# A change to a kernel

A Trainium2 kernel in raw Bass. Each change is traced through the code before it is run; then its result is given, and at the end why.

## The inputs

From the reference program:

~~~python
D_MODEL = 1024
BATCH = 1
SEQ = 1024
DEPTH = 2
GRID_W = 64
CTX_LEN = 256
EPS = 1e-6
NEG = -1e30
Q_BLOCK = 128
ROPE_DIM = 64
ROPE_THETA = 10000.0
A_HEADS = 8
A_KV_HEADS = 2
A_HEAD_DIM = ROPE_DIM
A_WINDOW = 128
B_HEADS = 4
B_HEAD_DIM = ROPE_DIM
C_HEADS = 4
C_Q_RANK = 256
C_KV_RANK = 128
C_NOPE_DIM = 128
C_ROPE_DIM = ROPE_DIM
C_V_DIM = 128
D_HEADS = 8
D_HEAD_DIM = 64
D_WIN_ROWS = 8
D_WIN_COLS = 16
MIX_EVEN = A_HEADS * A_HEAD_DIM + B_HEADS * 2 * B_HEAD_DIM
MIX_ODD = C_HEADS * C_V_DIM + D_HEADS * D_HEAD_DIM
EVEN_SPLITS = (A_HEADS * A_HEAD_DIM, A_KV_HEADS * A_HEAD_DIM, A_KV_HEADS * A_HEAD_DIM, B_HEADS * 2 * B_HEAD_DIM, B_HEADS * 2 * B_HEAD_DIM, B_HEADS * 2 * B_HEAD_DIM, MIX_EVEN)
ODD_SPLITS = (C_Q_RANK, C_KV_RANK, C_ROPE_DIM, D_HEADS * D_HEAD_DIM, D_HEADS * D_HEAD_DIM, D_HEADS * D_HEAD_DIM, MIX_ODD)
IN_EVEN = sum(EVEN_SPLITS)
IN_ODD = sum(ODD_SPLITS)
DEPTH_2 = 1
PLE_DIM = 256
HEAD_DIM = 64
ATTN_WIDTH = D_MODEL // 2
SSM_GROUP = 16
def setup_inputs(seed=0):
    out = dict(first_inputs(seed))
    for name, value in second_inputs(seed + 1).items():
        if name != "x":
            out[name + "_2"] = value
    return out
def setup_inputs(seed=0):
    import zlib
    import numpy as np
    out = dict(_drawn_inputs(seed))
    spreads = {}
    factors = {'ev_norm_g': 8.0,
     'ev_b_ada': 3.395,
     'ev_a_sink': 8.0,
     'ev_b_lambda': 8.0,
     'ev_b_subln_g': 8.0,
     'od_norm_g': 8.0,
     'od_b_ada': 4.978,
     'od_c_q_norm_g': 8.0,
     'od_c_kv_norm_g': 8.0,
     'od_d_rpb': 8.0,
     'final_norm_g': 3.056,
     'mix_norm_2': 8.0,
     'q_norm_2': 8.0,
     'k_norm_2': 8.0,
     'lambda_re_2': 64.0,
     'lambda_im_2': 55.016,
     'log_dt_2': 57.976,
     'b_re_2': 64.0,
     'b_im_2': 64.0,
     'c_re_2': 64.0,
     'c_im_2': 64.0,
     'b_glu_2': 40.836,
     'ple_norm_2': 64.0,
     'p_2': 2.893,
     'w_ple_gate_2': 4.329,
     'w_ple_proj_2': 2.895}
    for name, (base, spread) in spreads.items():
        noise = np.random.default_rng([zlib.crc32(name.encode()), seed]).standard_normal(out[name].shape)
        drawn = base * np.exp(spread * noise) if base else spread * noise
        out[name] = jnp.asarray(drawn.astype(out[name].dtype))
    for name, factor in factors.items():
        out[name] = (out[name] * factor).astype(out[name].dtype)
    return out
~~~

## The kernel

This version passes the check below. Parts that the changes do not touch are left out, as marked.

~~~python
import math
from contextlib import ExitStack
import numpy as np
import concourse.bass as bass
from concourse import mybir
F32 = mybir.dt.float32
ACT = mybir.ActivationFunctionType
ALU = mybir.AluOpType
AX_X = mybir.AxisListType.X
P = 128
D = 1024
KC = D // P
S = 1024
L = 256
NT = S // P
NTC = (S + L) // P
EPS = 1e-6
MASKED = -3e30
HD = 64
# ... lines 20 to 26 left out
def shape_constants():
# ... lines 28 to 39 left out
    mult = dilated_multiplicity(delta)
# ... lines 41 to 47 left out
    add = lambda ok: np.where(ok, 0.0, MASKED)
# ... lines 49 to 61 left out
class Ring:
# ... lines 63 to 79 left out
    def written(self, ins):
        ins.then_inc(self.full, 1)
    def consumed(self, ins, f):
        ins.then_inc(self.drained[self.side[f]], 1)
def build(nc, io, out):
    x, ctx_in = io["x"][0], io["ctx"][0]
    ctx = ExitStack()
    with ctx:
        def sb(name, n, dt=F32):
            return ctx.enter_context(nc.sbuf_tensor(name, [P, n], dt))
        def sem(name):
            return ctx.enter_context(nc.semaphore(name))
        dram = lambda name, shape: nc.dram_tensor(name, shape, F32, kind="Internal").ap()
# ... lines 93 to 95 left out
        y_even = dram("y_even", [S + L, D])
# ... lines 97 to 109 left out
        RP = sb("RP", 7168)
        RX = sb("RX", 3 * 1024)
        RS = sb("RS", 4 * 512)
# ... lines 113 to 118 left out
        gate = sb("gate", 2 * D)
# ... lines 120 to 136 left out
        s_dve = sem("dve_step")
# ... lines 138 to 142 left out
        s_sq = sem("square_sums_ready")
        s_var = sem("variance_ready")
        s_rstd = sem("rstd_ready")
        s_xn = sem("normed_tile_ready")
# ... lines 147 to 152 stand in the diff
        s_rope = sem("column_rotations_loaded")
        s_raw = sem("rpb_rows_loaded")
        s_table = sem("bias_tables_step")
# ... lines 156 to 159 left out
        s_ot = sem("pair_outputs_copied")
        s_rec = sem("pair_reciprocals_ready")
        s_mix = sem("combined_probabilities_ready")
# ... lines 163 to 210 left out
        diff_norm = cols(40)
        lam = cols(4)
        epsc = cols(1)
# ... lines 214 to 217 left out
        mix = cols(2)
        sums = cols(4).rearrange("p (i l) -> p i l", i=2)
# ... lines 220 to 266 left out
        def plan_groups(tiles, gain, modulated, by_columns=False):
# ... lines 268 to 270 left out
                g = {"tiles": tiles[at:at + n], "first": xn_count[0] + at, "after": None, "gain": gain, "mod": modulated,
                     "j": 1 if tiles[at] >= NT else 0, "by_columns": by_columns, "fills": [None] * KC, "planned": 0, "side": None}
# ... lines 273 to 290 left out
            r = {"kind": "norm", "tiles": [{"t": t, "x": new_x(), "rq": new_rms(), "xn": xn_count[0] + i}
                                           for i, t in enumerate(tiles)], "groups": gs, "jobs": jobs}
# ... lines 293 to 297 left out
        def plan_proj(src, k, ncols, kind, tiles, dst, side="dve", turns=0, lhs=None, gain=None, y=None, turned_by=None,
                      back=False, hooks=None, jobs={}, needs={}):
            n = new_weights(src, k, ncols)
            r = {"kind": kind, "w": n, "dst": dst, "turns": turns, "lhs": lhs or "h", "gain": gain, "y": y, "tiles": [],
                 "back": back}
# ... lines 303 to 316 left out
                r["tiles"].append(j)
# ... lines 318 to 339 left out
        def plan_pairs(kind, pairs, scale, asides=()):
# ... lines 341 to 355 left out
                cuts = list(range(len(tiles) % 4 if kind == "diff" else 0, len(tiles), 4))
# ... lines 357 to 402 left out
        def plan_out(w_out, tiles, yT, src, dst, kind, gain, modulated, schedule, gated_here=False):
            ws = [new_weights(kview(w_out[:, 512 * j:512 * j + 512]), KC, 512) for j in range(2)]
            gs = plan_groups(tiles, gain, modulated, kind == "gated")
            r = {"kind": kind, "w": ws, "yT": yT, "src": src, "dst": dst, "tiles": [], "groups": gs, "gated_here": gated_here,
                 "jobs": planned([(place, gs[g], n) for place, g, n in schedule])}
            for i, t in enumerate(tiles):
                r["tiles"].append({"t": t, "m": [None, None], "x": new_x(), "xn": xn_count[0] + i, "rq": new_rms(),
                                   "rq2": new_rms() if kind == "final" else None, "at": i, "turned": None})
# ... lines 411 to 415 left out
                r["tiles"][0]["turned"] = [turn.new("dve"), turn.new("act")]
            for i, c in r["order"]:
                if gated_here and c == 0 and i + 1 < len(tiles):
                    r["tiles"][i + 1]["turned"] = [turn.new("dve"), turn.new("act")]
                r["tiles"][i]["m"][c] = weights[ws[c]]["last"] = main.new("dve")
# ... lines 421 to 423 left out
        stages = []
        with_ctx, tokens = list(range(NTC)), list(range(NT))
# ... lines 426 to 436 left out
        stages += [plan_proj(kview(we[:, 0:512]), KC, 512, "rope", with_ctx, qaT, turns=4,
                             jobs=turns_a, needs={0: gs[0], 4: gs[1], 8: gs[2]}),
                   plan_proj(kview(we[:, 512:768]), KC, 256, "kv_window", with_ctx, (kaT, va), turns=2)]
        mask_window = RM[:, 0:384]
        def full_pieces(k0, w):
            return [{"at": at, "k0": k0 + at, "w": min(512, w - at), "add": None} for at in range(0, w, 512)]
        def short_first(k0, w):
            cuts = [0] + list(range(w % 512, w + 1, 512))
            return [{"at": a, "k0": k0 + a, "w": b - a, "add": None} for a, b in zip(cuts, cuts[1:]) if b > a]
        def banded_pieces(t, mask):
            lo, hi = max(t - 1, 0), min(t + 2, NT)
            local = [{"at": 0, "k0": lo * P, "w": (hi - lo) * P, "add": mask(t, lo, hi)}] if t < NT else []
            at = sum(pc["w"] for pc in local)
            tiles = (list(range(lo, hi)) if t < NT else []) + list(range(NT, NTC))
            return local + [{"at": at, "k0": S, "w": L, "add": None}], tiles
        pairs = []
        for t in with_ctx:
            for hp in range(4):
                pieces, tiles = banded_pieces(t, lambda t, lo, hi: mask_window[:, (lo - t + 1) * P:(hi - t + 1) * P])
                pairs.append({"t": t, "hp": hp, "first": hp == 0, "last": hp == 3, "pieces": pieces, "key_tiles": tiles,
                              "qk": [[(qaT[64 * a:64 * a + 64, hp, t * P:(t + 1) * P], kaT[64 * a:64 * a + 64, hp // 2, :])
                                      for a in range(2)]],
                              "v": va, "vc": [64 * (hp // 2)] * 2, "y": 128 * hp, "to": y_even[t * P:(t + 1) * P, 0:512]})
        stages.append(plan_pairs("window", pairs, HD ** -0.5, [even_rows]))
        qbT, kbT, vb = q_view(0, 4, 1280), q_view(5120, 4, 1280), q_view(10240, 10, 512)
        stages += [plan_proj(kview(we[:, 768:1280]), KC, 512, "rope", with_ctx, qbT, turns=4),
                   plan_proj(kview(we[:, 1280:1792]), KC, 512, "rope", with_ctx, kbT, turns=4),
                   plan_proj(kview(we[:, 1792:2304]), KC, 512, "copy", with_ctx, vb, side="act")]
        pairs = []
        for t in with_ctx:
            k0 = 0 if t < NT else S
            for h in range(4):
                pairs.append({"t": t, "hp": h, "first": h == 0, "last": h == 3, "pieces": short_first(k0, S + L - k0),
                              "key_tiles": list(range(k0 // P, NTC)),
                              "qk": [[(qbT[b:b + 64, h, t * P:(t + 1) * P], kbT[b:b + 64, h, :]) for b in (0, 64)]],
                              "v": vb, "vc": [128 * h], "y": 128 * h, "to": y_even[t * P:(t + 1) * P, 512:1024]})
        att_diff = plan_pairs("diff", pairs, HD ** -0.5, [odd_cols])
        stages.append(att_diff)
# ... lines 475 to 481 stand in the diff
        out_even = stages[-1]
        wo = io["od_w_in"][0]
        qnT, knT, vm, kpT = q_view(0, 4, 1024), q_view(4096, 4, 1280), q_view(9216, 10, 512), RQ[:, 14336:15616]
        qpT = RX[:, 0:2048].rearrange("p (a b) -> p a b", a=2)
        cqT = RP[:, 0:2048].rearrange("p (a b) -> p a b", a=2)
        ckvT = RP[:, 2048:3328].rearrange("p (a b) -> p a b", a=1)
# ... lines 488 to 490 left out
        stages.append(plan_proj(kview(wo[:, 0:448]), KC, 448, "latent_in", with_ctx, (cqT, ckvT, kpT), turns=4,
# ... lines 492 to 497 left out
        stages.append(plan_proj(kview(wkvb), 1, 1024, "copy", with_ctx, vm, side="act", lhs="ckv"))
        pairs = []
        for t in tokens:
            for hp in range(2):
                pairs.append({"t": t, "hp": hp, "first": hp == 0, "last": hp == 1, "pieces": full_pieces(0, S + L),
                              "key_tiles": list(range(NTC)),
                              "qk": [[(qnT[:, 2 * hp + a, t * P:(t + 1) * P], knT[:, 2 * hp + a, :]) for a in range(2)],
                                     [(qpT[64 * a:64 * a + 64, hp, t * P:(t + 1) * P], kpT[64 * a:64 * a + 64, :])
                                      for a in range(2)]],
                              "v": vm, "vc": [256 * hp, 256 * hp + 128], "y": 256 * hp, "to": y_odd[t * P:(t + 1) * P, 0:512]})
# ... lines 508 to 512 left out
        stages.append(plan_proj(kview(wo[:, 1472:1984]), KC, 512, "copy", with_ctx, vd, side="act"))
# ... lines 514 to 521 left out
        pairs = []
        for hp in range(4):
# ... lines 524 to 552 left out
        pairs = []
# ... lines 554 to 595 left out
        ple = {"kind": "ple", "w": [], "tiles": []}
# ... lines 597 to 602 left out
            ple["tiles"].append({"t": t, "m": fills, "x": new_x(), "jobs": [turns_ple.get((t, c), []) for c in range(2)],
                                 "needs": {0: gs[0], 4: gs[1]}.get(t)})
            for jobs in ple["tiles"][-1]["jobs"]:
# ... lines 606 to 610 left out
        block = ctx.enter_context(nc.Block())
        def xn_slot(i):
            return RP[:, (i % 7) * 1024:(i % 7 + 1) * 1024]
# ... lines 614 to 617 left out
        temp = RS[:, 1536:2048]
        def pair_slot(st, u, lane):
            kind = st["kind"]
            i = 2 * (u["at"] % (2 if kind == "latent" else 3)) + lane
            if kind in ("window", "grid"):
                return RP[:, 848 * i:848 * i + 848]
            return RP[:, 1280 * i:1280 * i + 1280] if i < 4 else RX[:, 1280 * (i - 4):1280 * (i - 3)]
# ... lines 625 to 627 left out
        pad_zero = RM[:, 384:756]
        p_nat = RQ[:, 8192:10240].rearrange("p (t c) -> p t c", t=8)
        w_proj = RQ[:, 10240:12288].rearrange("p (k c) -> p k c", k=2)
# ... lines 631 to 637 stand in the diff
                if s["kind"] in ("gated", "final", "plain"):
                    for j in s["tiles"]:
                        n[j["x"] % 3] += 16
                if s is stage:
                    break
            return n
        def y_blocks_until(stage):
            n = [0, 0]
            for s in stages:
                for u in s.get("pairs", []):
                    if u["last"]:
                        n[u["block"] % 2] += 16
                if s is stage:
# ... lines 651 to 653 left out
        last_norm = all_stages[1]["tiles"][-1]["xn"]
        gates_even_last = [s for s in all_stages if s["kind"] == "gate"][1]["tiles"][-1]["f"]
        row_m = RM[:, 0:1024]
        bank_o = psum[:, 7, :]
        def pair_turned(c):
            return RP[:, 5120 + c % 4 * 512:5632 + c % 4 * 512]
        def pair_out(g):
            return RS[:, 768 + P * (g % 2):768 + P * (g % 2) + P]
        def pair_block(st, b):
            if st["kind"] == "grid":
                return RQ[:, 14336 + 1024 * (b % 2):15360 + 1024 * (b % 2)]
            return YR[:, (b % 2) * 512:(b % 2 + 1) * 512]
        def normed_out(g, k, src):
            t0, n = g["tiles"][0] * P, len(g["tiles"]) * P
# ... lines 668 to 728 left out
        def _(gp):
# ... lines 730 to 743 left out
                    turn.wait_full(gp, out_mix["tiles"][i - 3]["turned"][1])
# ... lines 745 to 753 left out
            for st in stages:
                k = st["kind"]
                if k == "norm":
                    for j in st["tiles"]:
# ... lines 758 to 772 left out
                elif k == "ssm_prep":
                    turn.wait_drained(gp, prep["wt"][-1])
                    gp.dma_start(end_weights, RP[:, 0:4096]).then_inc(s_kept[0], 16)
                    gp.wait_ge(s_ca, 1)
                    gp.dma_start(out_weights[0], RQ[:, 8192:10496]).then_inc(s_kept[1], 16)
                    gp.dma_start(out_weights[1], RP[:, 4096:6400]).then_inc(s_kept[1], 16)
# ... lines 779 to 781 left out
                    gp.dma_start(rotations, RP[:, 0:4096]).then_inc(s_kept[3], 16)
                elif k in PAIRS:
# ... lines 784 to 787 left out
                        gp.wait_ge(s_xn, out_odd["tiles"][-1]["xn"] + 1)
# ... lines 789 to 793 left out
                    def table_step(ins):
                        tables[0] += 1
                        ins.then_inc(s_table, 1)
                        return tables[0]
                    def build_tables(hp):
                        gp.wait_ge(s_raw, 256 * (hp + 1))
                        if hp >= 2:
                            main.wait_drained(gp, ps[8 * (hp - 2) + 7]["pieces"][-1]["m"][1])
                        gp.wait_ge(s_table, table_step(gp.tensor_scalar(rpb_rows, rpb_rows, HD ** 0.5, None, ALU.mult)))
# ... lines 803 to 813 left out
                    def sink_columns(u):
# ... lines 815 to 818 left out
                        slots = RP[:, 0:6 * 848].rearrange("p (s c) -> p s c", s=6)
                        gp.tensor_scalar(slots[:, 2 * (u["at"] % 3):2 * (u["at"] % 3) + 2, u["w"]],
                                         sink[:, 2 * u["hp"]:2 * u["hp"] + 2], 1.0, None, ALU.mult).then_inc(s_sink, 1)
# ... lines 822 to 833 left out
                    for u in ps:
# ... lines 835 to 838 left out
                        if k == "grid" and u["hp"] + 2 < 4:
                            load_rpb(u["hp"] + 2)
                        b = u["block"]
                        src = pair_block(st, b)
                        if k in HALVES:
                            main.wait_drained(gp, u["back"])
                        else:
                            gp.wait_ge(s_ot, u["g"] + 1)
# ... lines 847 to 850 left out
                        if k == "grid" and u["hp"] + 2 < 4:
                            build_tables(u["hp"] + 2)
                    for i in range(2):
# ... lines 854 to 860 stand in the diff
                            gp.wait_ge(s_stage, y_stage_of[g - 4] + 1)
                        t = j["t"]
                        gp.dma_start(RP[:, 512 * (g % 4):512 * (g % 4) + 512],
                                     st["y"][0][t * P:(t + 1) * P, st["y"][1]:st["y"][1] + 512]).then_inc(s_yload[g % 4], 16)
                elif k in ("gated", "final", "plain"):
# ... lines 866 to 868 left out
                    def src_of(j):
                        t = j["t"]
                        if st["src"] is not None:
# ... lines 872 to 880 left out
                    ts = st["tiles"]
# ... lines 882 to 909 left out
                elif k == "ssm":
# ... lines 911 to 916 left out
                    gp.memset(RP[:, 0:4096], 0.0).then_inc(s_loc0, 1)
# ... lines 918 to 937 left out
                    load_y_and_gate(out_mix["tiles"][0])
                    gp.dma_start(p_nat, io["p_2"][0, 0].rearrange("(t p) c -> p t c", p=P)).then_inc(s_p, 16)
                    store_gate(st["gates"][12])
                    for j in out_mix["tiles"][1:3]:
# ... lines 942 to 946 left out
                    ts = st["tiles"]
                    for j, mixed in zip(ts[:2], out_mix["tiles"][5:7]):
# ... lines 949 to 959 left out
        def _(pe):
# ... lines 961 to 975 left out
                    for i in range(len(g["tiles"])):
# ... lines 977 to 1065 left out
            for si, st in enumerate(stages):
# ... lines 1067 to 1075 left out
                    ts = st["tiles"]
# ... lines 1077 to 1082 left out
                                last = pe.transpose(turn.bank(f)[:, b * P:(b + 1) * P], y_tile(j["at"])[:, c0:c0 + P], ident[:, :])
# ... lines 1084 to 1125 left out
                    for j in st["tiles"]:
# ... lines 1127 to 1153 left out
                        fs = [(main, st["tiles"][-1]["m"])]
# ... lines 1155 to 1160 left out
                elif k in PAIRS:
# ... lines 1162 to 1177 left out
                    def turn_chunk(u, ch):
                        if k == "diff":
                            pe.wait_ge(s_mix, u["at"] + 1)
# ... lines 1181 to 1183 left out
                        for i, (lane, at, _) in enumerate(ch["tiles"]):
# ... lines 1185 to 1187 left out
                    def pair_values(u, chunks):
                        settle(copied)
                        pe.wait_ge(s_ot, u["g"])
# ... lines 1191 to 1193 left out
                            for i, (lane, at, kt) in enumerate(ch["tiles"]):
# ... lines 1195 to 1204 left out
                    def turn_back(u):
                        pe.wait_ge(s_ot, u["g"] + 1)
# ... lines 1207 to 1333 left out
                    for j in st["tiles"]:
# ... lines 1335 to 1358 left out
        def vector_ssm_prep(dve, st, step, sig, drained, mark):
            tt, ts, stt = dve.tensor_tensor, dve.tensor_scalar, dve.scalar_tensor_tensor
# ... lines 1361 to 1461 left out
        def vector_ssm(dve, st, step, sig, drained, fence, mark):
            tt, ts, stt = dve.tensor_tensor, dve.tensor_scalar, dve.scalar_tensor_tensor
# ... lines 1464 to 1512 left out
        def _(dve):
            made, latest = {}, [None]
            def sig(ins, s, first=0):
                made[s.name] = made.get(s.name, first) + 1
                ins.then_inc(s, 1)
                latest[0] = (s, made[s.name])
            def fence():
                if latest[0]:
                    dve.wait_ge(*latest[0])
            def step(ins):
                sig(ins, s_dve)
                fence()
# ... lines 1525 to 1527 left out
            def drained(ring, ins, f):
                sig(ins, ring.drained["dve"])
            tt, ts, stt = dve.tensor_tensor, dve.tensor_scalar, dve.scalar_tensor_tensor
# ... lines 1531 to 1547 left out
            def rope(ps, heads, st_out, t, f=None):
# ... lines 1549 to 1559 left out
                else:
                    drained(main, last, f)
                    fence()
                return tt(st_out, st_out, temp[:, 0:64 * heads], ALU.add)
            def normed_groups(jobs):
                for g, k in jobs:
# ... lines 1566 to 1568 left out
                    n = len(g["tiles"]) * P
# ... lines 1570 to 1572 left out
                    if g["mod"]:
                        last = ts(o, src, sclc[:, g["j"], k:k + 1], modc[:, k, g["j"]:g["j"] + 1], ALU.mult, ALU.add)
                    else:
                        last = ts(o, src, ngain[g["gain"]][:, k:k + 1], None, ALU.mult)
                    drained(turn, last, f)
            def turned(st, j):
# ... lines 1579 to 1589 left out
                if st["gain"] == "subln":
                    last = ts(o, src, subg, None, ALU.mult)
                else:
                    last = dve.tensor_copy(o, src)
                drained(turn, last, j["f"])
# ... lines 1595 to 1600 stand in the diff
                    f = step["fill"]
                    main.wait_full(dve, f)
                    drained(main, dve.tensor_copy(mod_part(c), main.bank(f)), f)
                if not step["turned"]:
                    return
                if a["part"] == "cols":
# ... lines 1607 to 1611 left out
                    last = tt(modc[:, 4 * c - 4:4 * c, :], main.bank(f)[:, 0:8].rearrange("p (b j) -> p b j", j=2),
                              bada[layer][:, 4 * c - 4:4 * c].unsqueeze(2).broadcast_to([P, 4, 2]), ALU.add)
# ... lines 1614 to 1617 left out
                    for j in range(2):
                        last = stt(sclc[:, j, :], modc[:, 8:16, j], 1.0, ngain[layer], ALU.add, ALU.mult)
                    sig(last, s_mod)
                else:
                    if c == 1:
                        dve.wait_ge(s_bada, 16 * (layer + 1))
                    for j, f in enumerate(step["turned"]):
                        main.wait_full(dve, f)
                        last = tt(gate[:, j * D + 512 * c - 512:j * D + 512 * c], main.bank(f),
                                  bada_row[layer][:, 512 * c - 512:512 * c], ALU.add)
# ... lines 1628 to 1633 left out
            y_g = [0]
            unturned = None
            for si, st in enumerate(stages):
                k = st["kind"]
                if k == "norm":
                    for i, j in enumerate(st["tiles"]):
                        dve.wait_ge(s_rstd, j["rq"] + 1)
# ... lines 1641 to 1648 left out
                elif k in ("gated", "final", "plain"):
# ... lines 1650 to 1658 left out
                        drained(turn, dve.tensor_copy(product_turned(j["at"])[:, 0:4, :].rearrange("p k t -> p (k t)"), turn.bank(f)), f)
                    ts_ = st["tiles"]
# ... lines 1661 to 1664 left out
                    for i, c in st["order"]:
# ... lines 1666 to 1676 left out
                        if k == "plain":
                            drained(main, tt(xt[:, sl], main.bank(f), xt[:, sl], ALU.add), f)
                        else:
                            g0 = D if j["t"] >= NT else 0
                            drained(main, tt(temp, main.bank(f), gate[:, g0 + 512 * c:g0 + 512 * c + 512], ALU.mult), f)
                            main.wait_drained(dve, f)
                            step(tt(xt[:, sl], xt[:, sl], temp, ALU.add))
# ... lines 1684 to 1688 left out
                        if k == "final":
                            mark(s_sq2)
                            dve.wait_ge(s_rstd, j["rq"] + 1)
                            step(stt(xt, xt, rstd[:, j["rq"] % 8, 0:1], row_m, ALU.mult, ALU.mult))
                        mark(s_res)
                        normed_groups(st["jobs"].get((i, c), []))
                        rq = j["rq2"] if k == "final" else j["rq"]
                        dve.wait_ge(s_rstd, rq + 1)
                        sig(ts(xn_slot(j["xn"]), xt, rstd[:, rq % 8, 0:1], None, ALU.mult), s_xn)
# ... lines 1698 to 1703 left out
                elif k in PROJ:
                    if k == "latent_in":
                        dve.wait_ge(s_rope, 32)
                    for j in st["tiles"]:
                        f, t = j["m"], j["t"]
                        if k in ("copy", "ssm_in"):
                            unturned = None
                            continue
# ... lines 1712 to 1727 stand in the diff
                            main.wait_full(dve, f)
                            stage_free(j["st"])
                            bank = main.bank(f)
                            if k == "rope" or k == "rope_part":
                                n = 512 if k == "rope" else 256
                                if t < NT:
                                    last = rope(bank[:, 0:n], n // 64, so[:, 0:n], t, f)
                                    sig(last, s_stage)
                                else:
                                    drained(main, dve.tensor_copy(so[:, 0:n], bank[:, 0:n]), f)
                                    mark(s_stage)
                            elif k == "kv_window":
                                kd = so[:, 0:256].rearrange("p (v d c) -> p v d c", v=2, d=2)
                                if t < NT:
                                    step(rope(bank[:, 0:128], 2, so[:, 256:384], t))
                                else:
                                    step(dve.tensor_copy(so[:, 256:384], bank[:, 0:128]))
                                drained(main, dve.tensor_copy(st["dst"][1][:, t, :], bank[:, 128:256]), f)
                                for d in range(2):
                                    last = dve.tensor_copy(kd[:, :, d, :], so[:, 256:384].rearrange("p (v c) -> p v c", v=2))
                                sig(last, s_stage)
                            elif k == "latent_in":
                                rs = j["rq"] % 8
                                step(dve.tensor_copy(so[:, 0:384], bank[:, 0:384]))
                                dve.tensor_tensor_reduce(temp[:, 0:256], so[:, 0:256], so[:, 0:256], 1.0 / 256, 0.0,
                                                         ALU.mult, ALU.add, ssq[:, rs, 0:1])
                                sig(dve.tensor_tensor_reduce(temp[:, 256:384], so[:, 256:384], so[:, 256:384], 1.0 / 128, 0.0,
                                                             ALU.mult, ALU.add, ssq[:, rs, 1:2]), s_sq)
                                if t < NT:
                                    step(rope(bank[:, 384:448], 1, so[:, 384:448], t, f))
                                else:
                                    drained(main, dve.tensor_copy(so[:, 384:448], bank[:, 384:448]), f)
                                    fence()
                                dve.tensor_copy(so[:, 448:512], so[:, 384:448])
                                dve.wait_ge(s_rstd, j["rq"] + 1)
                                ts(so[:, 0:256], so[:, 0:256], rstd[:, rs, 0:1], None, ALU.mult)
                                sig(ts(so[:, 256:384], so[:, 256:384], rstd[:, rs, 1:2], None, ALU.mult), s_stage)
                            elif k == "qknorm":
# ... lines 1766 to 1768 left out
                                drained(main, dve.tensor_copy(so, bank), f)
# ... lines 1770 to 1773 left out
                                dve.wait_ge(s_rstd, j["rq"] + 1)
# ... lines 1775 to 1783 left out
                elif k in PAIRS:
                    ps = st["pairs"]
                    scale = st["scale"]
# ... lines 1787 to 1794 left out
                    def minima(u, lane, c):
# ... lines 1796 to 1798 left out
                        if k == "grid" and u["first"] and c == 0:
                            dve.wait_ge(s_tables, u["hp"] + 1)
                        slots = 2 if k == "latent" else 3
                        if u["at"] >= slots and c == 0:
                            if k == "diff" and lane:
                                dve.wait_ge(s_mix, u["at"] - 2)
                            for ft in ps[u["at"] - slots]["turned"][lane]:
                                turn.wait_full(dve, ft)
                        add = pc["add"][lane] if k == "grid" and pc["add"] is not None else pc["add"]
                        if add is None:
                            add = zero.broadcast_to([P, pc["w"]])
# ... lines 1810 to 1812 left out
                        elif k == "window":
                            start = sink[:, 2 * u["hp"] + lane:2 * u["hp"] + lane + 1]
# ... lines 1815 to 1817 left out
                        drained(main, dve.tensor_tensor_reduce(
                            pair_slot(st, u, lane)[:, pc["at"]:pc["at"] + pc["w"]], main.bank(f)[:, 0:pc["w"]], add,
                            -scale, start, ALU.add, ALU.min, mins[:, at, lane, c:c + 1]), f)
# ... lines 1821 to 1825 left out
                            if ch["c"] >= 4:
                                dve.wait_ge(s_chunk, ch["c"] - 3)
                            n = len(ch["tiles"]) * P
                            drained(turn, dve.tensor_copy(pair_turned(ch["c"])[:, 0:n], turn.bank(ch["f"])[:, 0:n]), ch["f"])
                    def divide(u):
                        at = u["at"] % 2
                        dve.wait_ge(s_pexp, 2 * u["g"] + 2)
                        r = recips[:, u["at"] % 3, :]
                        if u["at"] >= 3:
                            if k in HALVES:
                                main.wait_drained(dve, ps[u["at"] - 3]["back"])
                            else:
                                dve.wait_ge(s_ot, u["g"] - 2)
                        sig(dve.reciprocal(r, sums[:, at, :]), s_rec)
                        if k != "diff":
                            return
                        dve.wait_ge(s_rec, u["g"] + 1)
                        step(ts(mix[:, at:at + 1], r[:, 1:2], sums[:, at, 0:1], lam[:, 3:4], ALU.mult, ALU.mult))
# ... lines 1844 to 1858 stand in the diff
                        if k == "latent":
                            dve.wait_ge(s_chunk, u["turns"][-1]["c"] + 1)
                            o = pair_block(st, u["block"])[:, u["y"]:u["y"] + 2 * P].rearrange("p (l c) -> p l c", l=2)
                            r = recips[:, u["at"] % 3, :].unsqueeze(2).broadcast_to([P, 2, P])
                            sig(tt(o, bank_o[:, 0:2 * P].rearrange("p (l c) -> p l c", l=2), r, ALU.mult), s_ot, att_latent["pairs"][0]["g"])
                            return
                        main.wait_full(dve, u["back"])
                        o = pair_block(st, u["block"])[:, u["y"]:u["y"] + P].rearrange("p (l c) -> p l c", l=2)
                        r = recips[:, u["at"] % 3, :].unsqueeze(2).broadcast_to([P, 2, HD])
                        drained(main, tt(o, main.bank(u["back"])[:, 0:P].rearrange("p (l c) -> p l c", l=2), r, ALU.mult), u["back"])
# ... lines 1869 to 1872 left out
                    if k == "diff":
                        for u in ps[:2]:
                            diff_minima(u)
                        divide(ps[0])
                        for i, u in enumerate(ps):
                            for ahead in ps[i + 2:i + 3]:
# ... lines 1879 to 1889 stand in the diff
                            minima(ps[0], lane, c)
                    for i, u in enumerate(ps):
                        before = ps[i - 1] if i else None
# ... lines 1893 to 1907 left out
                        if nxt and nxt["aside"]:
                            if k == "latent" and before:
                                pair_y(before)
# ... lines 1911 to 1913 left out
                        if before and not (k == "latent" and nxt and nxt["aside"]):
                            pair_y(before)
                    turned_chunks(ps[-1], ps[-1]["turns"][2:])
                    pair_y(ps[-1])
                elif k == "ssm_prep":
                    vector_ssm_prep(dve, st, step, sig, drained, mark)
                elif k == "ssm":
                    vector_ssm(dve, st, step, sig, drained, fence, mark)
                elif k == "ple":
                    for i, j in enumerate(st["tiles"]):
                        xt = x_slot(j["x"])
                        dve.wait_ge(s_x[j["x"] % 3], 16 * (j["x"] // 3 + 1))
                        for c, (fg, fp) in enumerate(j["m"]):
                            so = stage_slot(ple_n)
# ... lines 1928 to 1930 left out
                            drained(main, tt(so, main.bank(fp), so, ALU.mult), fp)
# ... lines 1932 to 1935 left out
        def _(act):
            steps = [0]
            def step(ins):
                steps[0] += 1
                ins.then_inc(s_act, 1)
                act.wait_ge(s_act, steps[0])
            fn = act.activation
            def inverse_rms(rq, n, scale=1.0):
                step(fn(rstd[:, rq % 8, 0:n], ssq[:, rq % 8, 0:n], ACT.Ln, bias=epsc, scale=scale))
                fn(rstd[:, rq % 8, 0:n], rstd[:, rq % 8, 0:n], ACT.Exp, scale=-0.5).then_inc(s_rstd, 1)
# ... lines 1946 to 1949 left out
            def normed_groups(jobs):
                for g, k in jobs:
# ... lines 1952 to 1954 left out
                    n = len(g["tiles"]) * P
# ... lines 1956 to 1958 left out
                    if g["mod"]:
                        last = fn(o, src, ACT.Identity, scale=sclc[:, g["j"], k:k + 1],
                                  bias=modc[:, k, g["j"]:g["j"] + 1])
# ... lines 1962 to 1996 left out
            sq_index = {}
            for st in stages:
                for j in st.get("tiles", []) if st["kind"] in ("latent_in", "qknorm") else []:
# ... lines 2000 to 2027 left out
            fn(lam[:, 0:2], lam[:, 0:2], ACT.Exp).then_inc(s_lam, 1)
# ... lines 2029 to 2033 left out
            for si, st in enumerate(stages):
# ... lines 2035 to 2040 left out
                    for i, j in enumerate(st["tiles"]):
# ... lines 2042 to 2047 left out
                elif k in ("gated", "final", "plain"):
# ... lines 2049 to 2055 left out
                        product_out(st["tiles"][0])
                    for i, c in st["order"]:
                        j = st["tiles"][i]
                        if st["gated_here"] and c == 0 and i + 1 < len(st["tiles"]):
                            product_out(st["tiles"][i + 1])
# ... lines 2061 to 2071 left out
                        rq = j["rq2"] if k == "final" else j["rq"]
# ... lines 2073 to 2080 left out
                elif k in PROJ:
# ... lines 2082 to 2087 left out
                    for j in st["tiles"]:
                        f, t = j["m"], j["t"]
                        if k == "copy":
                            main.wait_full(act, f)
                            n = st["dst"].shape[2]
                            main.consumed(fn(st["dst"][:, t, :], main.bank(f)[:, 0:n], ACT.Copy), f)
                        elif k == "ssm_in":
                            main.wait_full(act, f)
                            main.consumed(fn(st["dst"][:, :, t, :], main.bank(f).rearrange("p (g c) -> p g c", g=32), ACT.Copy), f)
                        elif k == "gate":
                            main.wait_full(act, f)
                            stage_free(j["st"])
                            main.consumed(fn(stage_slot(j["st"]), main.bank(f), ACT.Silu), f)
                        elif k == "latent_in":
                            act.wait_ge(s_sq, sq_index[j["rq"]])
                            inverse_rms(j["rq"], 2)
                        elif k == "qknorm":
                            act.wait_ge(s_sq, sq_index[j["rq"]])
                            inverse_rms(j["rq"], 8)
                        if j["hook"] == "toeplitz":
                            for i, ft in enumerate(prep["tt"]):
                                main.wait_full(act, ft)
                                main.consumed(fn(toeplitz_rows[:, 8 * (i // 2) + i % 2:8 * (i // 2) + 8:2, :],
                                                 main.bank(ft)[0:16, :].rearrange("p (g m) -> p g m", g=4), ACT.Copy), ft)
                        if j["hook"] == "end":
                            for q, ft in enumerate(prep["wt"]):
                                turn.wait_full(act, ft)
                                turn.consumed(fn(end_turned[:, 2 * q:2 * q + 2, :, :].rearrange("p r j n -> p (r j n)"),
                                                 turn.bank(ft), ACT.Copy), ft)
                        if unturned is not None and turn.side[unturned[1]["f"]] == "act":
# ... lines 2118 to 2123 stand in the diff
                        unturned = None
                elif k in PAIRS:
                    ps = st["pairs"]
                    def exponential(u, lane):
# ... lines 2128 to 2133 left out
                        pr = pair_slot(st, u, lane)[:, 0:w]
                        n = len(u["pieces"])
                        fn(pr, pr, ACT.Exp, bias=mins[:, at, lane, n - 1:n], scale=-1.0,
                           accum_out=sums[:, at, lane:lane + 1]).then_inc(s_pexp, 1)
                    def turned_chunks(u, chunks):
                        for ch in chunks:
# ... lines 2140 to 2144 left out
                            n = len(ch["tiles"]) * P
                            turn.consumed(fn(pair_turned(ch["c"])[:, 0:n], turn.bank(ch["f"])[:, 0:n], ACT.Copy), ch["f"])
                    def pair_outputs(u):
                        if k == "latent":
                            return
                        act.wait_ge(s_chunk, u["turns"][-1]["c"] + 1)
                        if k == "diff":
                            if u["first"] and u["block"] >= 2:
                                act.wait_ge(s_ystore[u["block"] % 2], 16 * (u["block"] // 2))
                            fn(pair_block(st, u["block"])[:, u["y"]:u["y"] + P], bank_o[:, 0:P], ACT.Copy,
                               scale=recips[:, u["at"] % 3, 0:1]).then_inc(s_ot, 1)
                            return
                        if u["at"] >= 2:
                            main.wait_full(act, ps[u["at"] - 2]["back"])
                        fn(pair_out(u["g"]), bank_o[:, 0:P], ACT.Copy).then_inc(s_ot, 1)
                    if k == "diff":
                        for lane in (1, 0):
                            exponential(ps[0], lane)
                        for i, u in enumerate(ps):
                            if i + 1 < len(ps):
                                for lane in (1, 0):
                                    exponential(ps[i + 1], lane)
                            turned_chunks(u, u["turns"][:2])
                            if i:
# ... lines 2169 to 2177 stand in the diff
                    for i, u in enumerate(ps):
                        before = ps[i - 1] if i else None
                        nxt = ps[i + 1] if i + 1 < len(ps) else None
# ... lines 2181 to 2192 left out
                elif k == "ssm_prep":
                    act.wait_ge(s_param, 16 * N_PARAM)
                    fn(sp16[3], ldt, ACT.Exp).then_inc(s_a, 1)
                    act.wait_ge(s_d, 1)
                    fn(sp16[10], sp16[4], ACT.Exp)
                    fn(sp16[11], sp16[4], ACT.Exp, scale=8.0)
                    fn(sp16[12], sp16[7], ACT.Sin)
                    fn(sp16[13], sp16[9], ACT.Sin).then_inc(s_a, 1)
                elif k == "ssm":
                    for q, f in enumerate(st["ut"]):
                        turn.wait_full(act, f)
                        turn.consumed(fn(uT[:, 4 * q:4 * q + 4, :], turn.bank(f).rearrange("p (g m) -> p g m", g=4), ACT.Copy), f)
                    def gate_out():
# ... lines 2206 to 2210 left out
                        main.consumed(fn(stage_slot(n), main.bank(e["m"]), ACT.Silu), e["m"])
# ... lines 2212 to 2224 left out
                    for s, f in enumerate(st["glu"]):
                        main.wait_drained(act, f)
                        fn(glu_slot(s), glu_slot(s), ACT.Sigmoid).then_inc(s_a, 1)
# ... lines 2228 to 2236 left out
                    for j in st["tiles"]:
# ... lines 2238 to 2257 left out
~~~

## The check

Each version is built for the chip and then run in the instruction-level simulator with its race detector on. The run must end, and the outputs must be finite and agree with the reference within bounds. A version can fail by a data race, a semaphore race, a deadlock, NaN or inf, wrong values, a read of memory that it has not written, or a refusal by the build. The simulator fills memory that was never written with NaN and refuses most reads of bytes that still belong to an earlier tile.

## Change 1, to the kernel above

~~~diff
--- before.py
+++ after.py
@@ -147,6 +147,7 @@
         s_res = sem("residual_tile_ready")
         s_stage = sem("stage_ready")
         s_ystore = [sem("y_block0_stored"), sem("y_block1_stored")]
+        s_diff_y = sem("diff_blocks_loaded")
         s_yload = [sem(f"y_stage{i}_loaded") for i in range(4)]
         s_silu = sem("silu_ready")
         s_mask = sem("masks_loaded")
@@ -475,7 +476,8 @@
         yT = q_view(0, 8, 1280)
         stages += [plan_proj(kview(we[:, 2304 + 512 * j:2816 + 512 * j]), KC, 512, "gate", with_ctx, yT[:, 4 * j:4 * j + 4, :],
                              side="act", turns=4, turned_by="both",
-                             y=(y_even, 512 * j), gain=(None, "subln")[j]) for j in range(2)]
+                             y=((y_even, 0), None)[j], gain=(None, "subln")[j]) for j in range(2)]
+        gate_even = stages[-2:]
         first_group = [((4, 1), 0, 2), ((5, 0), 0, 2), ((5, 1), 0, 2), ((6, 0), 0, 2)]
         stages.append(plan_out(io["ev_w_out"][0], with_ctx, yT, None, x_mid, "gated", 1, True,
                                first_group + [((9, 0), 1, 3), ((8, 1), 1, 3), ((9, 1), 1, 2)]))
@@ -631,7 +633,8 @@
         pT = [RQ[:, 3072:4096], RQ[:, 12288:13312]]
         PAIRS = HALVES + ("diff", "latent")
         PROJ = ("rope", "kv_window", "copy", "gate", "latent_in", "rope_part", "qknorm", "ssm_in")
-        y_stage_of = [j["st"] for s in stages if s["kind"] == "gate" for j in s["tiles"]]
+        y_stage_of = [j["st"] for s in stages if s["kind"] == "gate" and s["y"] for j in s["tiles"]]
+        diff_y = RP[:, 2048:7168].rearrange("p (t c) -> p t c", t=NTC)
         def stored_until(stage):
             n = [0, 0, 0]
             for s in stages:
@@ -854,7 +857,10 @@
                         if y_stored[i]:
                             gp.wait_ge(s_ystore[i], y_stored[i])
                 elif k == "gate":
-                    for j in st["tiles"]:
+                    if st is gate_even[0]:
+                        for t in with_ctx:
+                            gp.dma_start(diff_y[:, t, :], y_even[t * P:(t + 1) * P, 512:1024]).then_inc(s_diff_y, 16)
+                    for j in st["tiles"] if st["y"] else ():
                         g = y_loaded[0]
                         y_loaded[0] += 1
                         if g >= 4:
@@ -1595,6 +1601,14 @@
             def stage_free(st_i):
                 if st_i >= 3:
                     turn.wait_full(dve, stage_fill[st_i - 3])
+            def diff_squares(t):
+                dve.wait_ge(s_diff_y, 16 * NTC)
+                fence()
+                for h in range(4):
+                    y = diff_y[:, t, P * h:P * h + P]
+                    ins = dve.tensor_tensor_reduce(temp[:, P * h:P * h + P], y, y, 1.0 / 128, 0.0, ALU.mult, ALU.add,
+                                                   diff_norm[:, 4 * t + h:4 * t + h + 1])
+                    sig(ins, s_sq if 4 * t + h == 39 else s_dve)
             def modulation(a, c):
                 layer, step = a["layer"], a["steps"][c]
                 if step["n"] is not None:
@@ -1712,16 +1726,19 @@
                         so = stage_slot(j["st"])
                         if k == "gate":
                             main.wait_drained(dve, f)
-                            dve.wait_ge(s_yload[y_g[0] % 4], 16 * (y_g[0] // 4 + 1))
-                            y = RP[:, 512 * (y_g[0] % 4):512 * (y_g[0] % 4) + 512]
-                            y_g[0] += 1
                             if st["gain"] is None:
+                                dve.wait_ge(s_yload[y_g[0] % 4], 16 * (y_g[0] // 4 + 1))
+                                y = RP[:, 512 * (y_g[0] % 4):512 * (y_g[0] % 4) + 512]
+                                y_g[0] += 1
                                 sig(tt(so, so, y, ALU.mult), s_stage)
+                                if st is gate_even[0] and 3 <= t < 8:
+                                    diff_squares(2 * t - 6)
+                                    diff_squares(2 * t - 5)
                             else:
                                 dve.wait_ge(s_rstd, att_diff["pairs"][-1]["rq"] + 1)
                                 for h in range(4):
                                     hs = slice(P * h, P * h + P)
-                                    last = stt(so[:, hs], y[:, hs], diff_norm[:, 4 * t + h:4 * t + h + 1], so[:, hs],
+                                    last = stt(so[:, hs], diff_y[:, t, hs], diff_norm[:, 4 * t + h:4 * t + h + 1], so[:, hs],
                                                ALU.mult, ALU.mult)
                                 sig(last, s_stage)
                         else:
@@ -1844,15 +1861,6 @@
                         p0, p1 = pair_slot(st, u, 0)[:, 0:u["w"]], pair_slot(st, u, 1)[:, 0:u["w"]]
                         sig(stt(p0, p1, mix[:, at:at + 1], p0, ALU.mult, ALU.add), s_mix)
                     def pair_y(u):
-                        if k == "diff":
-                            dve.wait_ge(s_ot, u["g"] + 1)
-                            y = pair_block(st, u["block"])[:, u["y"]:u["y"] + P]
-                            i = u["hp"]
-                            n = 4 * u["t"] + i
-                            ins = dve.tensor_tensor_reduce(temp[:, P * i:P * i + P], y, y, 1.0 / 128, 0.0, ALU.mult, ALU.add,
-                                                           diff_norm[:, n:n + 1])
-                            sig(ins, s_sq if u["rq"] is not None else s_dve)
-                            return
                         if u["first"] and u["block"] >= 2:
                             dve.wait_ge(s_ystore[u["block"] % 2], 16 * (u["block"] // 2))
                         dve.wait_ge(s_rec, u["g"] + 1)
@@ -1879,11 +1887,8 @@
                                 diff_minima(ahead)
                             for ahead in ps[i + 1:i + 2]:
                                 divide(ahead)
-                            if i:
-                                pair_y(ps[i - 1])
                             if u["aside"]:
                                 modulation(*u["aside"])
-                        pair_y(ps[-1])
                         continue
                     for c in range(len(ps[0]["pieces"])):
                         for lane in range(2):
@@ -2118,6 +2123,11 @@
                             turned(*unturned)
                         unturned = (st, j) if st["turns"] else None
                         normed_groups(j["jobs"])
+                    if st is gate_even[0]:
+                        act.preload_act_table_set("natural_log_exp_and_others")
+                        act.wait_ge(s_sq, sq_index[att_diff["pairs"][-1]["rq"]])
+                        step(fn(diff_norm, diff_norm, ACT.Ln, bias=epsc))
+                        fn(diff_norm, diff_norm, ACT.Exp, scale=-0.5).then_inc(s_rstd, 1)
                     if unturned is not None and stages[si + 1]["kind"] not in PROJ:
                         if turn.side[unturned[1]["f"]] == "act":
                             turned(*unturned)
@@ -2169,9 +2179,6 @@
                                 pair_outputs(ps[i - 1])
                             turned_chunks(u, u["turns"][2:])
                         pair_outputs(ps[-1])
-                        act.wait_ge(s_sq, sq_index[ps[-1]["rq"]])
-                        step(fn(diff_norm, diff_norm, ACT.Ln, bias=epsc))
-                        fn(diff_norm, diff_norm, ACT.Exp, scale=-0.5).then_inc(s_rstd, 1)
                         continue
                     for lane in range(2):
                         exponential(ps[0], lane)
~~~

### Trace

1. Hunks in order.
- New semaphore `s_diff_y`.
- The even gates: gate 0 keeps `y=(y_even, 0)`, gate 1 gets `None`; `gate_even` names both.
- `y_stage_of` skips gates without `y`; `diff_y` is `RP[:, 2048:7168]`, viewed as 10 by 512.
- Pool queue: ten loads into `diff_y` at gate 0; y-stage loads only where `st["y"]`.
- New `diff_squares(t)`: writes `temp` and `diff_norm`, signals `s_dve` or `s_sq`.
- Vector gate body: `s_yload` and `y_g` only for gain `None`; squares at 3 <= t < 8; the subln branch reads `diff_y`.
- `pair_y` loses its diff branch, and both diff call sites go.
- ScalarE: Ln and Exp of `diff_norm` move from the end of diff to the end of gate 0, after a table preload.

2. Names and space. `gate_even = stages[-2:]` follows `stages +=` of exactly two gates. Columns 2048..7167 of RP are 5120 = 10*512, and RP has 7168. The y slots `RP[:, 512 * (g % 4):...]` end at 2048, so the two regions do not overlap. No SBUF is added. `sb` makes all 128 partitions, and the loads are [128, 512] fp32 on both sides.

3. Do the ten loads overwrite live diff data? Diff pair slots are RP 0..5119 (i < 4) and RX; `pair_turned` is RP 5120..7167, so every byte was used. Before the gates the Pool queue passes `gp.wait_ge(s_ystore[i], y_stored[i])` for both blocks. The last store (block 9) was issued after `gp.wait_ge(s_ot, u["g"] + 1)` for pair 39. That increment hangs on ScalarE's copy of `bank_o`, which waited on `s_chunk` for the pair's last chunk. The PE chunk matmuls read `pair_turned`, and those were filled from transposes of the pair slots. Matmuls complete in program order by the Trainium skill, so all earlier slot reads are over. The Vector mix `stt(p0, p1, ...)` precedes its transposes through `s_mix`, and the exponentials precede `divide` through `s_pexp`. All slot accesses are behind the store wait, so this closes.

4. Are the bytes loaded from y_even complete? Ten blocks alternate between two stores' semaphores; the queue waits for both totals. The skill requires the full completion count before a dependent DMA is issued, and that wait supplies it. Rows reach 9*128+128 = 1280 = S+L, columns 512..1023 of 1024.

5. `s_diff_y`: ten increments of 16; the only wait is `dve.wait_ge(s_diff_y, 16 * NTC)` = 160. The skill warns that a partial shared count can be met by another DMA's engines. Here only the grand total is used, so no mixture satisfies it early. Gate 1's reads come later on the same Vector queue.

6. Loop of squares. t=3 calls 0 and 1; t=5 calls 4 and 5; t=7 calls 8 and 9. All ten tiles are covered. n = 4*t+h runs 0..39; only 39 (tile 9, h 3) signals `s_sq`. The old code also gave 39 `s_dve` and one `s_sq`, in the same column order. Does `sq_index` still hold? Its visible entries follow stage order: diff, then latent_in and qknorm. Between diff's end and gate 0's t=7 the Vector queue runs only gate work, which signals `s_stage`, so the ordinal is unchanged.

7. `temp` is RS 1536..2047; stage slots lie below 1536 (the slot function is left out, but `stage_free` counts three). Four reduces write disjoint 128-column parts. The next call's `fence()` waits on the latest signal, so reuse by `diff_squares(1)` follows the fourth reduce of `diff_squares(0)`. The first call's fence covers the `s_stage` product. VectorE is strict FIFO by the skill, so the signal of reduce 39, with the calls' fences behind it, covers the earlier columns for ScalarE.

8. Operands: `tensor_tensor_reduce` reads the same fp32 SBUF tensor twice at partition 0, so the quadrants agree. The subln `stt` has so, diff_y and a [P,1] scalar, also all at partition 0.

9. y-stage counts. Gate 0 uses g=0..9: first trip slot 0 waits 16; g=4 waits for `y_stage_of[0]+1`; g=9 uses slot 1 at count 48. Vector `y_g` advances in the same cases, computing 16*(9//4+1)=48. The next gates with `y` begin at g=10, slot 2, waiting for `y_stage_of[6]`, a gate 0 stage already done; the Vector expects 16*(10//4+1)=48 there, matching loads g=2, 6, 10. Gate 1 adds nothing on either side. This relies on later gates having gain `None` exactly when they have `y`; their plan lines are left out.

10. Deadlock question: ScalarE, after its tile 9 Silu, waits for `s_sq`. The Vector queue needs t=7 finished: its main fill was drained by the Silu, its y load needs stage 3, and its turns concern earlier tiles. The unturned tile 9 comes after the ScalarE wait, but nothing in Vector t=3..7 needs it. Turn of tile 8 needs `s_stage` of tile 8, which follows the squares, also without any ScalarE action still pending. Then Exp raises `s_rstd`, and Vector gate 1 tile 0 passes. No cycle.

11. `s_rstd` ordinal: the diff `rq` is planned before out_even's `new_rms()`, and the gates take none visibly. The increment stays between the same neighbours. `step(...)` separates Ln from Exp in place.

12. Waits removed with `pair_y`: the Vector's `s_ot, g+1`. Did anything rest on it? `recips` reuse at pair u waits separately for `s_ot, u["g"] - 2`, which is pair u-3 copied. `mins` for pair i+2 is written after `divide(i)`, which waited `s_pexp, 2*g+2`, so ScalarE has read the old minimum. Pair slots: lane 1 waits `s_mix`, and lane 0 waits for the turned fills. YR reuse waits on `s_ystore` in ScalarE, and its Vector reader is gone. The `sums` guard in `exponential` is left out, but pair u+2's exponentials need its minima, and `diff_minima` of u+2 is issued after `divide(u)` on the Vector queue. `divide` itself reads `sums` there, in FIFO order with the minima; the mix column read of sums is before too. Modulation's scratch is left out.

13. Later users of `diff_y` bytes: in the gated stage ScalarE's `xn_slot` writes wait for `s_res`, which the Vector queue marks behind gate 1's reads, and the Vector `xn_slot` writes wait for `s_rstd` after that. x tiles go to RX. No visible access by another engine touches RP 2048.. during the gates.

14. Table preload: Silu, then Ln/Exp, then Silu again. The Trainium skill says a function absent from the active set yields garbage, and that a back-end pass normally places a load before each activation needing one. How `preload_act_table_set` and the gate prologue behave is in left-out lines; no fault is shown.

15. Weighing. No certain or possible fault was found. The riskiest new access is the load into `RP[:, 2048:7168]` over diff's probability slots; `gp.wait_ge(s_ystore[i], y_stored[i])`, behind the last `s_ot`, closes it. Residual risk is in unseen modulation scratch and the table preload. The forecast is a pass.

Verdict before the run: it passes the check (chance of passing: 86 in 100).

### Result

The version passed the check. It also gave the right result on a Trainium2 chip.

## Why change 1 passed

A near version failed with a data race:

~~~text
RaceCondition: Single-core race (core 0)
WRITE(RS) without proper synchronization with prior op WRITE(RS) which is DVE instruction #1184, but this WRITE is only synchronized with DVE instructions through #1180.
Prior Instruction I-13637 : DVE TENSOR_TENSOR_REDUCE wait:S[diff_blocks_loaded]>=160 out=[dt.float32@RS_set+1536:[[2048, 128], [1, 128]], dt.float32@small_set+254:[[344, 128], [1, 1]]] in=[dt.float32@RP_set+2048:[[7168, 128], [1, 128]], dt.float32@RP_set+2048:[[7168, 128], [1, 128]], 0, 0.0078125] isa_opcode=174 verify=True op_name=TENSOR_TENSOR_REDUCE rd1_en=True subdim=0 shape=CustomDveShape.TTSS imm2=0.0 row=2 perf_max=0 stateful=False 
[cut]
~~~

From that version to this one:

~~~diff
--- before.py
+++ after.py
@@ -1604,4 +1604,5 @@
             def diff_squares(t):
                 dve.wait_ge(s_diff_y, 16 * NTC)
+                fence()
                 for h in range(4):
                     y = diff_y[:, t, P * h:P * h + P]
@@ -1847,8 +1848,4 @@
                         at = u["at"] % 2
                         dve.wait_ge(s_pexp, 2 * u["g"] + 2)
-                        if k == "diff":
-                            step(ts(mix[:, at:at + 1], sums[:, at, 0:1], lam[:, 3:4], sums[:, at, 1:2], ALU.mult, ALU.mult))
-                            p0, p1 = pair_slot(st, u, 0)[:, 0:u["w"]], pair_slot(st, u, 1)[:, 0:u["w"]]
-                            sig(stt(p0, p1, mix[:, at:at + 1], p0, ALU.mult, ALU.add), s_mix)
                         r = recips[:, u["at"] % 3, :]
                         if u["at"] >= 3:
@@ -1858,4 +1855,10 @@
                                 dve.wait_ge(s_ot, u["g"] - 2)
                         sig(dve.reciprocal(r, sums[:, at, :]), s_rec)
+                        if k != "diff":
+                            return
+                        dve.wait_ge(s_rec, u["g"] + 1)
+                        step(ts(mix[:, at:at + 1], r[:, 1:2], sums[:, at, 0:1], lam[:, 3:4], ALU.mult, ALU.mult))
+                        p0, p1 = pair_slot(st, u, 0)[:, 0:u["w"]], pair_slot(st, u, 1)[:, 0:u["w"]]
+                        sig(stt(p0, p1, mix[:, at:at + 1], p0, ALU.mult, ALU.add), s_mix)
                     def pair_y(u):
                         if u["first"] and u["block"] >= 2:
@@ -2159,5 +2162,4 @@
                             if u["first"] and u["block"] >= 2:
                                 act.wait_ge(s_ystore[u["block"] % 2], 16 * (u["block"] // 2))
-                            act.wait_ge(s_rec, u["g"] + 1)
                             fn(pair_block(st, u["block"])[:, u["y"]:u["y"] + P], bank_o[:, 0:P], ACT.Copy,
                                scale=recips[:, u["at"] % 3, 0:1]).then_inc(s_ot, 1)
~~~

The easiest place to break is `diff_squares`. It now runs twice in a row for each of t = 3..7, and every call writes the same four 128-column parts of `temp` as a by-product. From `diff_squares(2 * t - 6)` to `diff_squares(2 * t - 5)`, the h = 0 output lands on the same bytes. `fence()` waits for the latest signal, so the second call starts after the first call's fourth reduce.

The near version lacked that line. Its message names a prior reduce at `RS_set+1536`, 128 columns, carrying `wait:S[diff_blocks_loaded]>=160`. It is thus the first reduce of a call, #1184, while the later writer was synchronized only through #1180. The later instruction is cut; it is likely h = 0 of the next call. The deciding rule fits the message: an overlapping Vector write needs a wait or an explicit drain, queue order alone not being accepted. No printed line reads the squares in `temp`; the needed sums go to `diff_norm`. Harm from the missing fence on a chip is therefore unlikely, and not run.

The ten loads over RP 2048..7167 are held by `gp.wait_ge(s_ystore[i], y_stored[i])`, behind the final `s_ot`, and the Vector reads by `dve.wait_ge(s_diff_y, 16 * NTC)`, which is 160. Dropping the old Vector wait on `s_ot` is safe because its `pair_block` read left with it.

The trace in hindsight. Step 7 decided it: it tests the reuse of `temp` by `diff_squares(1)` and closes it with `fence()`, the line whose absence raced. The counts in steps 6 and 9 recompute: tiles 0..9, column 39 last, load g=9 at 48 and g=10 in slot 2 at 48. Step 13's "x tiles go to RX" rests on a left-out slot function, step 9 on left-out gate plans, step 11 on a left-out `rq` plan, and step 12 leaves modulation scratch unseen. The pass reports no fault from these or from step 14's table preload, and the chip result was also right.

To carry over. When per-pair work that dumps into a shared scratch is gathered into back-to-back calls on VectorE, check that a semaphore wait orders each call's writes after the previous call's, even if the scratch is not read.
